# A change to a kernel

A Trainium2 kernel in raw Bass. Each change is traced through the code before it is run; then its result is given, and at the end why.

## The inputs

From the reference program:

~~~python
D_MODEL = 1024
BATCH = 1
SEQ = 512
DEPTH = 1
N_META = 16
BLOCK_Q = 128
EPS = 1e-6
NEG_INF = -1e30
SSM_WIDTH = D_MODEL // 2
SSM_GROUP = 16
SSM_GROUPS = SSM_WIDTH // SSM_GROUP
SSM_STATE = 64
DT_MIN = 1e-3
DT_MAX = 1e-1
ATT_HEADS = 4
QK_DIM = 64
V_DIM = 2 * QK_DIM
ATT_WIDTH = ATT_HEADS * V_DIM
QK_COLS = ATT_HEADS * 2 * QK_DIM
IN_COLS = SSM_WIDTH + 2 * QK_COLS + ATT_WIDTH + 2 * D_MODEL
SPLITS = (SSM_WIDTH,
          SSM_WIDTH + QK_COLS,
          SSM_WIDTH + 2 * QK_COLS,
          SSM_WIDTH + 2 * QK_COLS + ATT_WIDTH,
          SSM_WIDTH + 2 * QK_COLS + ATT_WIDTH + D_MODEL)
D_FF = ((8 * D_MODEL // 3 + 127) // 128) * 128
CONV_W = 3
DEPTH_2 = 2
CHUNK = 64
D_MIX = D_MODEL
GROUP_W = D_MIX // 4
NORM_EPS = 1e-6
MASK_VALUE = -1e30
GATE_FLOOR = 1e-20
A_KERNEL = 31
B_HEADS = 4
B_DK = GROUP_W // B_HEADS
B_DV = GROUP_W // B_HEADS
C_HEADS = 4
C_HEADDIM = GROUP_W // C_HEADS
C_GROUPS = 2
C_STATE = 128
C_CONV = 4
D_HEADS = 4
D_Q_RANK = 256
def setup_inputs(seed=0):
    out = dict(first_inputs(seed))
    for name, value in second_inputs(seed + 1).items():
        if name != "x":
            out[name + "_2"] = value
    return out
def setup_inputs(seed=0):
    import zlib
    import numpy as np
    out = dict(_drawn_inputs(seed))
    spreads = {}
    factors = {'ssm_a_re': 8.0,
     'ssm_a_im': 2.803,
     'ssm_log_dt': 2.808,
     'ssm_b_re': 3.942,
     'ssm_b_im': 3.935,
     'ssm_c_re': 3.981,
     'ssm_c_im': 3.941,
     'ssm_glu_b': 8.0,
     'q_norm_g': 4.218,
     'k_norm_g': 4.335,
     'subln_g': 3.981,
     'conv_b': 6.959,
     'post_norm_g_2': 3.042,
     'a_dw_b_2': 4.817,
     'a_ln_g_2': 8.0,
     'a_ln_b_2': 8.0,
     'a_pw_b_2': 5.95,
     'b_norm_g_2': 6.365,
     'c_norm_g_2': 3.848,
     'd_qa_g_2': 8.0,
     'd_kva_g_2': 8.0}
    for name, (base, spread) in spreads.items():
        noise = np.random.default_rng([zlib.crc32(name.encode()), seed]).standard_normal(out[name].shape)
        drawn = base * np.exp(spread * noise) if base else spread * noise
        out[name] = jnp.asarray(drawn.astype(out[name].dtype))
    for name, factor in factors.items():
        out[name] = (out[name] * factor).astype(out[name].dtype)
    return out
~~~

## The kernel

This version passes the check below. Parts that the changes do not touch are left out, as marked.

~~~python
from contextlib import ExitStack
import numpy as np
import concourse.bass as bass
from concourse import mybir
F32 = mybir.dt.float32
I32 = mybir.dt.int32
ACT = mybir.ActivationFunctionType
ALU = mybir.AluOpType
AX = mybir.AxisListType
P = 128
D = 1024
KD = D // P
NMETA = 16
SEQ = 512
T = SEQ + NMETA
H = T // 2
# ... lines 17 to 21 left out
HEADS = 4
# ... lines 23 to 28 left out
NB4 = T // 4
S5A, S5B = 11, 12
QKR = 96
VEC1 = [("g1", 8), ("qg", 1), ("kg", 1), ("d", 4), ("glub", 4), ("g2", 8), ("cw0", NFF), ("cw1", NFF), ("cw2", NFF),
# ... lines 33 to 39 stand in the diff
    for name, n in table:
        out[name] = (at, at + n)
        at += n
# ... lines 43 to 45 left out
CC, NCC = columns(CONSTS)
# ... lines 47 to 54 left out
NSW = 2048
SWQ, SWR, SWK, SWV, SWP = 0, 768, 1024, 1280, 1536
# ... lines 57 to 59 left out
    def __call__(self, name, add=1):
# ... lines 61 to 64 left out
def build(nc, a, out):
    with ExitStack() as ctx:
        def sb(name, shape, dt=F32):
            return ctx.enter_context(nc.sbuf_tensor(name, shape, dt))
        SEMS = {}
# ... lines 70 to 72 left out
        PS = [ctx.enter_context(nc.psum_tensor(f"PS{p}", [P, 2, 512], F32)) for p in range(4)]
        for b in range(8):
            sem(f"ba{b}")
# ... lines 76 to 87 left out
        for name in ("par_in", "cst_in", "sc_far", "g_full", "ones_in", "eps_ready", "v_zero", "v_ready", "s5_dt", "ys_gelu",
                     "out_done", "dve_step", "act_step", "pool_step", "sq_ready", "rms_root", "hn_ready", "s5_x", "s5_ph",
                     "s5_ph_free", "s5_s", "s5_s_free", "s5_y", "trig_arg", "trig", "s5_in", "bb_raw", "bb", "cc", "s5_bt", "dk",
                     "toep_z", "toep_k", "toep", "x_again", "qk_sq", "qk_root", "qk_n", "sc_ready", "ex_ready", "w_comb", "wt_ready",
# ... lines 92 to 99 stand in the diff
        HN = sb("HN", [P, KD, T])
        R = sb("R", [P, T])
        PJ = sb("PJ", [P, NPROJ, T])
        V = sb("V", [P, 5, 512])
# ... lines 104 to 106 left out
        def c(name, lo=0, n=None, rows=P):
            s, e = CC[name]
            return cst[0:rows, s + lo:e if n is None else s + lo + n]
# ... lines 110 to 174 left out
        PJ2 = PJ[:].rearrange("p a b -> p (a b)")[:, 0:NPROJ * SEQ].rearrange("p (a b) -> p a b", a=NPROJ)
        HNf = HN[:].rearrange("p a b -> p (a b)")
        XK = X[:, :, NMETA:T]
        SW = V[:].rearrange("p a b -> p (a b)")[:, 0:NSW]
# ... lines 179 to 215 left out
        KRR = R[:, 0:SEQ]
# ... lines 217 to 229 left out
        CQ = PJ2[:, 18:20, :]
        WD = PJ2[:, 17:19, :].rearrange("p a b -> p (a b)").rearrange("p (a b c) -> p a b c", a=2, b=4)
        BT = PJ2[:, 17:19, :].rearrange("p a b -> p (a b)").rearrange("p (t c) -> p t c", t=4)
        QR = PJ2[:, 20:24, :]
        KF = PJ2[:, 24:28, :]
        rr = slice(64, QKR)
        def bank(b):
            return PS[b // 2][:, b % 2, :]
        def ps(p):
            return PS[p][:].rearrange("p a b -> p (a b)")
        def halves(p, rows=P):
# ... lines 241 to 276 left out
        def _(pe):
# ... lines 278 to 283 left out
                if counted:
                    n.base[f"free{p}"] = n.base.get(f"free{p}", 0) + 1
            def slot(k):
# ... lines 287 to 300 stand in the diff
                s, value = n.now("hn_ready")
                pe.wait_ge(s, value - (KD - 1 - b))
            pe.wait_ge(SEMS["ones_in"], 16)
            norm_sum()
            def proj(k, p, first=False):
                slot(k % 4)
                put(p)
                for h in range(2):
                    for b in range(KD):
                        if first and h == 0:
                            chunk_in(b)
                        ins = mm(PS[p][:, h, 0:H], ring[:, k % 4, b * P:b * P + P], HN[:, b, h * H:h * H + H],
# ... lines 313 to 349 left out
                    ins = nc.tensor.transpose(ps(p)[:, x * P:x * P + P], BB[:, g // 2, 8 * (g % 2) + x, :], c("ident"))
# ... lines 351 to 435 left out
                    ins = nc.tensor.transpose(o, WC[0:rows, t % 2, k0:k0 + P], c("ident", 0, rows, rows))
# ... lines 437 to 487 left out
                    ins = nc.tensor.transpose(ps(h)[:, t * P:t * P + rows], OR[0:rows, h * 5 + t, :], c("ident", 0, rows, rows))
# ... lines 489 to 503 left out
            for i in range(2):
                for k in range(WSLOTS):
                    s = (2 + k) % 4
                    slot(s)
                    for x in range(2):
                        p = 2 * (k % 2) + x
                        put(p)
                        for h in range(2):
                            for b in range(4):
                                src = PJ[:, (8 + b) if x == 0 else (4 + b), h * H:h * H + H]
                                ins = mm(PS[p][:, h, 0:H], ring[:, s, (4 * x + b) * P:(4 * x + b) * P + P], src,
# ... lines 515 to 519 left out
            for i in range(2):
                for k in range(WSLOTS):
# ... lines 522 to 524 left out
                    for h in range(2):
                        for b in range(KD):
                            ins = mm(PS[k][:, h, 0:H], ring[:, s, b * P:b * P + P], PJ[:, 12 + b, h * H:h * H + H],
                                     start=(b == 0), stop=(b == KD - 1))
# ... lines 529 to 535 stand in the diff
                    slot(s)
                    put(k)
                    for h in range(2 if k % 2 == 0 else 1):
                        for b in range(KD):
                            dst = PS[k][:, h, 0:257] if k % 2 == 0 else PS[k][:, 0, :]
                            src = HN[:, b, 14 + 257 * h:271 + 257 * h] if k % 2 == 0 else HN[:, b, NMETA:T]
# ... lines 542 to 567 left out
            def take(b):
                s, uses = n.now(f"bf{b}")
                if uses:
                    pe.wait_ge(s, uses)
                n(f"bf{b}")
            turned = [0]
            for l in range(LAYERS):
                take(0)
                for k in range(KD):
                    pe.wait_ge(*n("sq_ready"))
# ... lines 578 to 580 left out
                def part(j, lo=0, hi=KD):
# ... lines 582 to 585 left out
                    for i in range(lo, hi):
                        if j == 0:
                            chunk_in(i)
                        ins = mm(bank(b), ring[:, r, i * P:i * P + P], HN[:, i, 0:SEQ], start=(i == 0), stop=(i == KD - 1))
                        if i == 0:
                            freed(ins, (r - 1) % WSLOTS)
                    if hi == KD:
                        ins.then_inc(SEMS[f"ba{b}"], 1)
                def half(i):
                    part(10 + i // 2, 4 * (i % 2), 4 * (i % 2) + 4)
                def d_sums():
                    pe.wait_ge(*n("d_tok"))
                    take(2)
                    for b in range(2):
                        ins = mm(bank(2), c("ones"), SQD[:, b, :], start=(b == 0), stop=(b == 1))
                    ins.then_inc(SEMS["ba2"], 1)
# ... lines 602 to 618 stand in the diff
                        take(b)
                        mm(bank(b)[0:64], SW[:, hk:hk + 64], CK, start=True, stop=True).then_inc(SEMS[f"ba{b}"], 1)
                def d_values():
                    for x in range(2):
                        take(2 + x)
                        for t in (2 * x, 2 * x + 1):
                            ins = mm(bank(2 + x)[:, (t % 2) * 256:(t % 2) * 256 + 256], CK[:, t * P:t * P + P], SW[:, SWV:SWV + 256],
                                     start=True, stop=True)
                        ins.then_inc(SEMS[f"ba{2 + x}"], 1)
                def d_score(h, t):
                    b = 2 + t % 2
                    take(b)
                    mm(bank(b)[:, 0:t * P + P], QF[0:QKR, h, t * P:t * P + P], KF[0:QKR, h, 0:t * P + P],
                       start=True, stop=True).then_inc(SEMS[f"bd{b}"], 1)
                def d_turn(t):
# ... lines 634 to 638 left out
                        ins = nc.tensor.transpose(bank(4)[:, b * P:b * P + P], SD[:, t, b * P:b * P + P], c("ident"))
                    ins.then_inc(SEMS["d_tr"], 1)
# ... lines 641 to 646 left out
                def d_out():
                    pe.wait_ge(*n("d_mul"))
# ... lines 649 to 651 left out
                            ins = nc.tensor.transpose(bank(2 + cc)[:, t * P:t * P + P], OD[:, t, cc * P:cc * P + P], c("ident"))
                        ins.then_inc(SEMS[f"bd{2 + cc}"], 1)
                def b_diag():
                    pe.wait_ge(*n("b_mul"))
                    for cc in range(2):
                        take(6 + cc)
                        mm(bank(6 + cc), c("pair64"), MB[:, cc, :], start=True, stop=True).then_inc(SEMS[f"bd{6 + cc}"], 1)
                def b_level(i):
# ... lines 660 to 662 left out
                    for x in range(8):
                        cc, t = x // 4, x % 4
                        for hh in range(2):
# ... lines 666 to 669 left out
                            if x == 7:
                                ins.then_inc(SEMS[f"bd{6 + hh}" if i < 4 else f"ba{6 + hh}"], 1)
                def b_values():
                    pe.wait_ge(*n("b_tok"))
                    for x in range(2):
# ... lines 675 to 677 left out
                            ins = nc.tensor.transpose(bank(6 + x)[:, y * P:y * P + P], PJ2[:, 4 + cc, t * P:t * P + P], c("ident"))
                        ins.then_inc(SEMS[f"ba{6 + x}"], 1)
                def b_keys():
                    pe.wait_ge(*n("b_mul"))
                    for x in range(2):
# ... lines 683 to 685 left out
                            ins = nc.tensor.transpose(bank(6 + x)[:, y * P:y * P + P], BK[:, cc, t * P:t * P + P], c("ident"))
                        ins.then_inc(SEMS[f"ba{6 + x}"], 1)
# ... lines 688 to 711 left out
                def b_sums():
                    pe.wait_ge(*n("b_tok"))
                    for cc in range(2):
                        take(4 + cc)
                        mm(bank(4 + cc), c("pair64"), SQB[:, cc, :], start=True, stop=True).then_inc(SEMS[f"ba{4 + cc}"], 1)
# ... lines 717 to 736 left out
                def c_decay():
                    pe.wait_ge(*n("c_mul"))
                    for h in range(4):
                        take(2 + h)
                        mm(bank(2 + h), c("sel4", h * P, P, 4), AC4[0:4, :], start=True, stop=True).then_inc(SEMS[f"ba{2 + h}"], 1)
# ... lines 742 to 753 left out
                            ins = nc.tensor.transpose(bank(b0 + x)[:, y * P:y * P + P], PJ2[:, src + cc, t * P:t * P + P], c("ident"))
# ... lines 755 to 762 left out
                def c_states():
                    pe.wait_ge(*n("c_mul"))
                    pe.wait_ge(*n("c_tok"))
# ... lines 766 to 772 left out
                def c_out():
                    pe.wait_ge(*n("c_mul", 2))
# ... lines 775 to 786 left out
                def c_sums():
                    pe.wait_ge(*n("c_tok"))
                    for g in range(2):
                        take(4 + g)
                        mm(bank(4 + g), c("ones"), SQC[:, g, :], start=True, stop=True).then_inc(SEMS[f"ba{4 + g}"], 1)
                part(0)
                part(1)
                part(2)
                part(3)
# ... lines 796 to 805 stand in the diff
                d_query(2)
                d_query(3)
                part(7)
# ... lines 809 to 813 left out
                pe.wait_ge(*n("d_tok"))
# ... lines 815 to 894 left out
                take(2)
                for i in range(KD):
                    j = NPROJ + i
                    slot(j % WSLOTS)
                    take(j % 2)
                    for x, src in enumerate((24, 25, 26, 27, 20, 21, 22, 23)):
                        if i == 0 and x % 2 == 0:
                            pe.wait_ge(*n("y_done"))
                        b = src - 20
                        ins = mm(bank(j % 2), ring[:, j % WSLOTS, b * P:b * P + P], PJ2[:, src, :], start=(x == 0), stop=(x == KD - 1))
# ... lines 905 to 914 stand in the diff
            n = Tally("act", act, SEMS)
            af = nc.scalar.activation
# ... lines 917 to 919 left out
            def mark(name):
                act.drain().then_inc(SEMS[name], 1)
# ... lines 922 to 924 left out
            def norm(src, ready, nb=2, width=H):
                log_exp()
                for k in range(KD):
                    ready(k)
                    af(HN[:, k, 0:nb * width], src[:, k, :], ACT.Square).then_inc(SEMS["sq_ready"], 1)
                root(nb, width)
            def root(nb=2, width=H):
# ... lines 932 to 934 left out
                af(R[:, 0:nb * width], R[:, 0:nb * width], ACT.Exp, scale=-0.5).then_inc(SEMS["rms_root"], 1)
# ... lines 936 to 938 left out
            for k in range(KD):
                act.wait_ge(SEMS[f"x_in{k}"], 16)
                af(HN[:, k, :], X[:, k, :], ACT.Square).then_inc(SEMS["sq_ready"], 1)
# ... lines 942 to 948 left out
            af(DK.rearrange("p a (i n) -> p a i n", i=4),
               MG[:, :, 4].rearrange("p (i a) -> p a i", a=4).unsqueeze(3).broadcast_to([P, 4, 4, NB4]),
               ACT.Copy).then_inc(SEMS["dk"], 1)
            log_exp()
            def evac1(name, dst):
                p = BANK[name]
                act.wait_ge(*n(f"act_full{p}"))
                af(two(PJ[:, dst, :]), halves(p), ACT.Copy).then_inc(SEMS[f"free{p}"], 1)
# ... lines 957 to 959 left out
            def sqroot(name, j):
                p = BANK[name]
                act.wait_ge(*n(f"act_full{p}"))
                af(two(RT[:, j, :]), halves(p), ACT.Ln, bias=epsc[:, 0:1], scale=1.0 / 64).then_inc(SEMS[f"free{p}"], 1)
                step(act.drain())
                af(RT[:, j, :], RT[:, j, :], ACT.Exp, scale=-0.5).then_inc(SEMS["qk_root"], 1)
# ... lines 966 to 1009 left out
            for a_ in range(4):
                for r in range(2):
                    p = BANK[f"x{a_}{'ri'[r]}"]
                    act.wait_ge(*n(f"act_full{p}"))
                    af(two(XS[:, a_, r, :]), halves(p), ACT.Copy).then_inc(SEMS[f"free{p}"], 1)
# ... lines 1015 to 1041 left out
            for k in range(2):
                act.wait_ge(*n(f"act_full{k}"))
                af(two(PJ[:, 12 + k, :]), halves(k), ACT.Tanh, scale=0.5).then_inc(SEMS[f"free{k}"], 1)
            def queries(h):
                af(QS[:, :], PJ[:, h + 4, :], ACT.Copy)
                af(KS[:, :], PJ[:, h + 8, :], ACT.Copy).then_inc(SEMS["qst"], 1)
# ... lines 1048 to 1052 left out
            def gate(k, h):
                act.wait_ge(*n("g_full"))
                af(PJ[:, 12 + k, h * H:h * H + H], PS[h][:, 1, 0:H], ACT.Tanh, scale=0.5).then_inc(SEMS[f"g_free{h}"], 1)
# ... lines 1056 to 1063 left out
            def turned(t):
# ... lines 1065 to 1068 left out
                af(WT[0:NMETA, 0, 0:rows], PS[3][0:NMETA, 1, 0:rows], ACT.Copy).then_inc(SEMS["wt_ready"], 1)
            def weighed(h, t):
# ... lines 1071 to 1074 left out
                af(OR[0:rows, h * 5 + t, :], PS[1][0:rows, 0, 0:P], ACT.Copy, scale=rs).then_inc(SEMS["free1"], 1)
# ... lines 1076 to 1110 left out
            af(st[:, OS:OS + 5 * HEADS], st[:, OS:OS + 5 * HEADS], ACT.Exp, scale=-0.5).then_inc(SEMS["o_root"], 1)
            gate(15, 1)
            for h in range(HEADS):
                act.wait_ge(*n(f"act_full{h}"))
                af(PJ[:, h + 4, 0:NMETA], ps(h)[:, 0:NMETA], ACT.Copy, scale=lamc[:, 6:7])
                af(PJ[:, h + 4, NMETA:T], ps(h)[:, P:P + SEQ], ACT.Copy, scale=lamc[:, 6:7]).then_inc(SEMS[f"free{h}"], 1)
            for m in range(4):
                act.wait_ge(*n(f"act_full{m}"))
                af(two(TH[:, m, :]), halves(m), ACT.Tanh, scale=0.5, bias=glub2[:, m:m + 1]).then_inc(SEMS["glu_th"], 1)
            log_exp()
            for i in range(2):
                for k in range(WSLOTS):
                    act.wait_ge(*n("h_ready"))
                    af(HN[:, i * 4 + k, :], X[:, i * 4 + k, :], ACT.Square).then_inc(SEMS["sq_ready"], 1)
            root()
            nc.scalar.preload_act_table_set("gelu_apprx_tanh_and_others")
            for i in range(NFF // 2):
                for m in range(2):
                    act.wait_ge(*n(f"act_full{2 * m}"))
                    af(FA[:, :].rearrange("p (a b) -> p a b", a=2), PS[2 * m][:, :, 0:257], ACT.Copy).then_inc(SEMS["ffa"], 1)
# ... lines 1131 to 1135 left out
            def full(b):
                act.wait_ge(*n(f"ba{b}"))
            def released(ins, b):
                ins.then_inc(SEMS[f"bf{b}"], 1)
            for l in range(LAYERS):
                log_exp()
                for k in range(KD):
                    if l == 0:
                        act.wait_ge(SEMS["x1_ready"], k // 2 + 1)
                    else:
                        act.wait_ge(*n(f"x2_{'eo'[k % 2]}"))
                    af(HN[:, k, 0:SEQ], XK[:, k, :], ACT.Square).then_inc(SEMS["sq_ready"], 1)
                full(0)
                ins = af(R[:, 0:SEQ], bank(0), ACT.Ln, bias=epsc[:, 0:1], scale=1.0 / D)
                released(ins, 0)
                step(act.drain())
                af(R[:, 0:SEQ], R[:, 0:SEQ], ACT.Exp, scale=-0.5).then_inc(SEMS["rms_root"], 1)
                def evac(j, dst, func=ACT.Copy):
                    full(j % 2)
                    released(af(PJ2[:, dst, :], bank(j % 2), func, scale=1.0 if func == ACT.Copy else 0.5), j % 2)
                def evac_sq(j, dst, x):
                    full(j % 2)
                    af(SQD[:, x, :], bank(j % 2), ACT.Square)
                    released(af(PJ2[:, dst, :], bank(j % 2), ACT.Copy), j % 2)
                def evac_gate(j, dst, x):
# ... lines 1161 to 1172 stand in the diff
                    x = SD[:, t, 0:t * P + P]
                    af(x, x, ACT.Exp, bias=sd[:, t:t + 1], scale=-1.0, accum_out=sd[:, 4 + t:5 + t])
                    mark("d_ex")
                def d_turned(t):
                    act.wait_ge(*n("d_tr"))
                    af(WD[:, t % 2, 0:t + 1, :], bank(4)[:, 0:t * P + P].rearrange("p (a b) -> p a b", b=P), ACT.Copy)\
                        .then_inc(SEMS["d_wt"], 1)
                def b_rect(i):
                    m = 1 << i
                    act.wait_ge(SEMS["b_zero"], 1)
                    full(6)
                    full(7)
                    for b in range(P // (2 * m)):
                        r0 = 2 * m * b
                        ins = af(BS[r0:r0 + m, :, :, r0 + m:r0 + 2 * m],
                                 PS[3][r0:r0 + m].rearrange("p h (x q) -> p h x q", x=8)[:, :, :, m * b:m * b + m], ACT.Copy)
                    released(ins, 6)
                    mark("bf7")
                    mark("b_act")
                def c_tanh(m):
                    act.wait_ge(*n("c_dve"))
                    af(PJ2[:, 10 + m, :], CX[:, m % 3, :], ACT.Tanh).then_inc(SEMS["c_th"], 1)
                evac_sq(0, 18, 0)
# ... lines 1196 to 1202 stand in the diff
                full(3)
                released(af(RD[:, 1, :], bank(3), ACT.Ln, bias=epsc[:, 0:1], scale=1.0 / P), 3)
                step(act.drain())
                af(RD[:, :, :], RD[:, :, :], ACT.Exp, scale=-0.5).then_inc(SEMS["d_root"], 1)
                evac(4, 6)
                evac(5, 7)
                act.wait_ge(*n("c_dve"))
# ... lines 1210 to 1218 stand in the diff
                af(LB[:, 4:6], LB[:, 4:6], ACT.Tanh, scale=0.5).then_inc(SEMS["b_act"], 1)
                evac(6, 8, ACT.Tanh)
                query(2)
                query(3)
                evac(7, 9, ACT.Tanh)
                mark("a_act")
                for g in range(2):
                    for x in range(2):
                        b = 4 + 2 * g + x
                        full(b)
                        released(af(KF[0:64, 2 * g + x, :], bank(b)[0:64], ACT.Copy), b)
                for x in range(2):
                    full(2 + x)
                    released(af(VD[:, 2 * x:2 * x + 2, :].rearrange("p a b -> p (a b)"), bank(2 + x), ACT.Copy), 2 + x)
# ... lines 1233 to 1238 left out
                for h in range(HEADS):
# ... lines 1240 to 1266 left out
                    if h == 2:
# ... lines 1268 to 1271 left out
                        af(RA, RA, ACT.Exp, scale=-0.5).then_inc(SEMS["a_act"], 1)
# ... lines 1273 to 1293 left out
                    if h == 2:
                        c_tanh(1)
                        act.wait_ge(*n("a_dve"))
                        af(SQA[:, :, :], CA[:, :, :], ACT.Tanh, scale=0.5).then_inc(SEMS["a_act"], 1)
# ... lines 1298 to 1319 left out
                act.wait_ge(*n("c_dve"))
                af(WCOL[:, :, :], WCOL[:, :, :], ACT.Exp).then_inc(SEMS["c_act"], 1)
                evac_gate(23, 27, 3)
                mark("gate_th")
                act.wait_ge(*n("c_dve"))
                af(DD[:, :, :], DD[:, :, :], ACT.Exp).then_inc(SEMS["c_act"], 1)
                act.wait_ge(*n("b_dve"))
                af(SQB[:, :, :], ACC[:, :, :], ACT.Square).then_inc(SEMS["b_tok"], 1)
                act.wait_ge(*n("g_used"))
# ... lines 1329 to 1334 left out
                af(RB[:, :, :], RB[:, :, :], ACT.Exp, scale=-0.5).then_inc(SEMS["b_act"], 1)
                evac_gate(25, 25, 1)
                mark("gate_th")
                act.wait_ge(*n("g_used"))
                evac_gate(26, 22, 2)
                log_exp()
                act.wait_ge(*n("c_dve"))
                af(SQC[:, :, :], YC[:, :, :], ACT.Square).then_inc(SEMS["c_tok"], 1)
# ... lines 1343 to 1346 left out
                af(RC[:, :, :], RC[:, :, :], ACT.Exp, scale=-0.5).then_inc(SEMS["c_act"], 1)
# ... lines 1348 to 1350 left out
                for i in range(KD):
                    full(i % 2)
                    af(PJ2[:, i, :], bank(i % 2), ACT.Square).then_inc(SEMS["y_sq"], 1)
# ... lines 1354 to 1357 left out
                af(R[:, 0:SEQ], R[:, 0:SEQ], ACT.Exp, scale=-0.5).then_inc(SEMS["rms_root"], 1)
        @block.gpsimd
        def _(pool):
# ... lines 1361 to 1394 left out
            def wide(x, m):
                return x.unsqueeze(1).broadcast_to([QKR - 64, m, SEQ])
            for l in range(LAYERS):
                if l == 0:
                    pool.wait_ge(SEMS["o_norm"], 1)
                    pool.dma_start(PAR2[:, :, :], a["par2"]).then_inc(SEMS["par2_in"], 16)
                    pool.dma_start(SW[:, :], a["small"][0]).then_inc(SEMS["small_in"], 16)
# ... lines 1402 to 1408 stand in the diff
                for h in range(HEADS):
                    pool.wait_ge(*n("d_qe"))
                    tt(QF[rr, h, :], QF[rr, h, :], COS[rr, :], ALU.mult)
                    step(tt(QR[rr, h, :], QR[rr, h, :], SIN[rr, :], ALU.mult))
                    tt(QF[rr, h, :], QF[rr, h, :], QR[rr, h, :], ALU.add).then_inc(SEMS["d_q"], 1)
                pool.wait_ge(*n("d_q", HEADS))
                pool.wait_ge(*n("c_acb"))
                pool.wait_ge(*n("c_x", 6))
                for g in range(2):
                    x = PJ2[:, 14 + g, :].unsqueeze(1).broadcast_to([P, 2, SEQ])
# ... lines 1419 to 1421 left out
                if l + 1 < LAYERS:
                    pool.wait_ge(*n("w2_free"))
                    pool.dma_start(SW[:, :], a["small"][l + 1]).then_inc(SEMS["small_in"], 16)
                for k in range(0, KD, 2):
                    pool.wait_ge(*n("yo"))
                    tt(XK[:, k, :], XK[:, k, :], PJ2[:, 8 + k, :], ALU.add).then_inc(SEMS["x2_e"], 1)
                pool.wait_ge(*n("x2_e", KD // 2))
        @block.vector
        def _(dve):
# ... lines 1431 to 1433 left out
            def link(ins):
                ins.then_inc(SEMS["dve_step"], 1)
                dve.wait_ge(*n("dve_step"))
            def mark(name):
                dve.drain().then_inc(SEMS[name], 1)
            def post(name):
                dve.sem_inc(SEMS[name], 1)
# ... lines 1441 to 1448 left out
            def norm(x, gain, width, t0=0):
                dve.wait_ge(*n("rms_root"))
                for k in range(KD):
                    stt(HN[:, k, 0:width], x[:, k, :], gain(k), R[:, 0:width], ALU.mult, ALU.mult).then_inc(SEMS["hn_ready"], 1)
# ... lines 1453 to 1547 left out
            for a_ in range(4):
                pr, pi = PH[:, a_ % 2, 0, :], PH[:, a_ % 2, 1, :]
                xr, xi = XS[:, a_, 0, :], XS[:, a_, 1, :]
                t0, t1 = T2[:, 0, :], T2[:, 1, :]
# ... lines 1552 to 1582 left out
            def scores(h, t):
# ... lines 1584 to 1587 left out
                for j in range(2):
# ... lines 1589 to 1593 left out
                    stt(SX[0:rows, t % 3, j, 0:main], c("dist", SEQ - P + NMETA - q0, main, rows), slope,
                        PS[2 + j][0:rows, 0, 0:main], ALU.mult, ALU.add).then_inc(SEMS[f"free{2 + j}"], 1)
# ... lines 1596 to 1628 left out
            tt(OR[:, :, :], OR[:, :, :], o.unsqueeze(2).broadcast_to([P, 5 * HEADS, P]), ALU.mult).then_inc(SEMS["o_norm"], 1)
# ... lines 1630 to 1634 left out
            for i in range(2):
                for k in range(WSLOTS):
# ... lines 1637 to 1640 left out
                    stt(g, g, 1.0, halves(p), ALU.add, ALU.mult).then_inc(SEMS[f"free{p}"], 1)
                    dve.wait_ge(*n(f"dve_full{p + 1}"))
                    stt(two(JK2[:, :]), two(PJ[:, m + 20, :]), 1.0, halves(p + 1), ALU.add, ALU.mult)\
# ... lines 1644 to 1646 left out
            post("mix_ready")
            for i in range(2):
                for k in range(WSLOTS):
                    dve.wait_ge(*n(f"dve_full{k}"))
                    if i == 0 and k == 0:
                        dve.wait_ge(SEMS["x_again"], 16 * KD)
# ... lines 1653 to 1658 stand in the diff
                    def col(name):
                        return par1[:, bass.ds(i * 2 + (m + V1[name][0]), 1)]
                    dve.wait_ge(*n("ffa"))
# ... lines 1662 to 1667 left out
                    tt(hid[:, i * 2 + m, :], GL[:, :], PS[2 * m + 1][:, 0, :], ALU.mult).then_inc(SEMS[f"free{2 * m + 1}"], 1)
                    join()
            post("hid_done")
# ... lines 1671 to 1685 left out
            for p in range(4):
                dve.wait_ge(*n(f"dve_full{p}"))
                x = X[:, 2 * p:2 * p + 2, NMETA:T]
                tt(x, x, PS[p][:, :, :], ALU.add).then_inc(SEMS["x1_ready"], 1)
# ... lines 1690 to 1692 left out
            def released(ins, b):
                ins.then_inc(SEMS[f"bf{b}"], 1)
            dve.wait_ge(SEMS["par2_in"], 16)
            for l in range(LAYERS):
# ... lines 1697 to 1702 left out
                dve.wait_ge(*n("d_misc"))
                link(ts(DT4, PJ2[0:4, 16, :], v2(l, "dtb", rows=4), None, ALU.add))
                stt(R[0:4, 0:SEQ], DT4, -1.0, DT4, ALU.mult, ALU.max).then_inc(SEMS["c_dve"], 1)
# ... lines 1706 to 1708 left out
                stt(CK, CK, v2(l, "kvg"), RD[:, 1, :], ALU.mult, ALU.mult).then_inc(SEMS["d_mul"], 1)
                dve.wait_ge(*n("c_act"))
# ... lines 1711 to 1713 left out
                v.tensor_tensor_scan(AC4, c("keep", 0, SEQ, 4), AC4, 0.0, ALU.mult, ALU.add).then_inc(SEMS["c_mul"], 1)
# ... lines 1715 to 1726 left out
                    released(v.tensor_tensor_reduce(SD[:, t, 0:w_], bank(2 + t % 2)[:, 0:w_], c("mlamask", SEQ - w_, w_), 1.0, 3.0e38,
                                                    ALU.add, ALU.min, sd[:, t:t + 1]), 2 + t % 2)
# ... lines 1729 to 1791 left out
                def b_end():
# ... lines 1793 to 1798 left out
                    stt(z, z, 0.5, ACC[:, :, :], ALU.mult, ALU.mult).then_inc(SEMS["y_done"], 1)
# ... lines 1800 to 1820 left out
                def a_end():
# ... lines 1822 to 1824 left out
                    stt(z, z, 0.5, SQA[:, :, :], ALU.mult, ALU.mult).then_inc(SEMS["y_done"], 1)
                def conv(m):
                    dve.wait_ge(*n("c_in"))
# ... lines 1828 to 1840 left out
                def c_gate():
                    dve.wait_ge(*n("gate_th"))
                    z = PJ2[:, 20:22, :]
                    stt(z, GT[0], 1.0, z, ALU.add, ALU.mult).then_inc(SEMS["g_used"], 1)
                def d_gate():
                    dve.wait_ge(*n("gate_th"))
                    z = PJ2[:, 26:28, :]
                    stt(z, GT[1], 1.0, z, ALU.add, ALU.mult).then_inc(SEMS["g_used"], 1)
                dcol, acol = COL[:, :, 0:4], COL[:, :, 4:8]
                def c_seg():
# ... lines 1851 to 1859 left out
                    tt(d16, d16, c("causal").unsqueeze(1).broadcast_to([P, 16, P]), ALU.add).then_inc(SEMS["c_dve"], 1)
                def c_wide():
                    dve.wait_ge(*n("c_act"))
# ... lines 1863 to 1872 left out
                def c_score():
                    dve.wait_ge(*n("c_act"))
# ... lines 1875 to 1892 left out
                def c_outs():
# ... lines 1894 to 1897 left out
                    stt(YC[:, :, :], YC[:, :, :], 0.5, PJ2[:, 20:22, :], ALU.mult, ALU.mult).then_inc(SEMS["c_dve"], 1)
                def c_end():
                    dve.wait_ge(*n("c_act"))
                    for g in range(2):
                        ins = stt(PJ2[:, 20 + g, :], YC[:, g, :], v2(l, "cng", g), RC[:, g, :], ALU.mult, ALU.mult)
                    ins.then_inc(SEMS["y_done"], 1)
# ... lines 1904 to 1927 left out
                if l == 0:
                    dve.wait_ge(SEMS["b_zero"], 1)
# ... lines 1930 to 1994 left out
                c_outs()
                b_end()
# ... lines 1997 to 2002 stand in the diff
                    link(stt(PJ2[:, 9 + k, :], HNY[:, k + 1, :], v2(l, "post", k + 1), R[:, 0:SEQ], ALU.mult, ALU.mult))
                    tt(XK[:, k + 1, :], XK[:, k + 1, :], PJ2[:, 9 + k, :], ALU.add).then_inc(SEMS["x2_o"], 1)
def chunks(w, cols):
    w = w[:, cols]
    return w.reshape(w.shape[0] // P, P, w.shape[1]).transpose(1, 0, 2).reshape(P, -1)
def slices(lo, n):
    return [slice(lo + P * k, lo + P * k + P) for k in range(n)]
def table(spec, values):
    out = np.zeros((P, sum(n for _, n in spec)), np.float32)
# ... lines 2012 to 2018 left out
def layout(x):
    f = {k: np.asarray(v) for k, v in x.items()}
    z = {}
    z["xT"] = np.ascontiguousarray(np.concatenate([f["meta_tokens"], f["x"][0]], 0).T).reshape(KD, P, T)
    w = f["w_in"][0]
    slots = [chunks(w, s) for s in slices(0, 12)]
    wv = w[:, 1536:2048].reshape(KD, P, 512)
    slots += [wv[2 * k:2 * k + 2].transpose(1, 0, 2).reshape(P, 1024) for k in range(4)]
# ... lines 2027 to 2031 left out
    up = f["w_up"][0]
    for a_, b_ in zip(slices(0, NFF), slices(NFF * P, NFF)):
# ... lines 2034 to 2045 stand in the diff
        slots += [chunks(w2, s) for s in slices(c0, 6)]
        for o in (c0 + 772, c0 + 1444, 6 * 256, 512):
            slots += two(o)
        wo2 = f["w_out_2"][l].reshape(4, 256, D)[[2, 0, 1, 3]].reshape(D, D)
        slots += [chunks(wo2, s) for s in slices(0, 8)]
    z["wst"] = np.stack(slots)
    s5w = np.zeros((P, 5, 16, 32), np.float32)
    for k in range(16):
        for g2 in range(2):
# ... lines 2055 to 2057 left out
            s5w[st_, 2, k, ch] = f["ssm_c_re"][0, 2 * k + g2].T
            s5w[st_, 3, k, ch] = f["ssm_c_im"][0, 2 * k + g2].T
        for s_ in range(4):
            for j in range(32):
                s5w[32 * s_ + j, 4, k, j] = f["ssm_d"][0].reshape(-1)[32 * k + j]
    z["s5w"] = s5w.reshape(P, 5, 512)
    def cols(v):
        return v.reshape(-1, P).T
    z["par1"] = table(VEC1, {
        "g1": cols(f["norm1_g"][0]), "qg": np.tile(f["q_norm_g"][0], 2)[:, None], "kg": np.tile(f["k_norm_g"][0], 2)[:, None],
        "d": cols(f["ssm_d"][0].reshape(-1)), "glub": cols(f["ssm_glu_b"][0]), "g2": cols(f["norm2_g"][0]),
        "cw0": cols(f["conv_w"][0, 0]), "cw1": cols(f["conv_w"][0, 1]), "cw2": cols(f["conv_w"][0, 2]),
        "cb": cols(f["conv_b"][0]), "are": cols(f["ssm_a_re"][0].reshape(-1)), "aim": cols(f["ssm_a_im"][0].reshape(-1)),
# ... lines 2071 to 2080 stand in the diff
    mla[:64, SEQ - 64:] = -NEG
    sel4 = np.zeros((P, 4, P))
    for k in range(4):
        sel4[k, k] = 1.0
    invf = np.zeros((P, 1))
    invf[64:96, 0] = np.tile(np.float32(10000.0) ** (-np.arange(0, 32, 2, dtype=np.float32) / np.float32(32)), 2)
    keep = np.ones((P, SEQ))
    keep[:, ::P] = 0.0
    lvl = np.zeros((P, 4, 64))
    for i in range(4):
        for q in range(64):
# ... lines 2092 to 2098 stand in the diff
        pw = f["a_pw_w_2"][l].reshape(2, P, 2, P)
        par = table(VEC2, {
            "pre": cols(f["pre_norm_g_2"][l]), "post": cols(f["post_norm_g_2"][l]),
            "dww": np.concatenate([f["a_dw_w_2"][l], np.zeros((1, 256), np.float32)]).reshape(32, 2, P).transpose(2, 1, 0).reshape(P, 64),
            "dwb": cols(f["a_dw_b_2"][l]), "lng": cols(f["a_ln_g_2"][l]), "lnb": cols(f["a_ln_b_2"][l]), "pwb": cols(f["a_pw_b_2"][l]),
            "lbl": cols(f["b_lb_logits_2"].reshape(-1)), "bng": cols(f["b_norm_g_2"][l]), "ccw": cols(f["c_conv_w_2"][l].reshape(-1)),
            "ccb": cols(f["c_conv_b_2"][l]), "dtb": f["c_dt_bias_2"][l][:, None], "alog": f["c_a_log_2"][l][:, None],
# ... lines 2106 to 2112 stand in the diff
    z["par2"] = np.stack(par2, 1)
    z["pos"] = np.broadcast_to(f["positions_2"].astype(np.int32), (P, SEQ)).copy()
    sgn = np.ones((P, 1))
# ... lines 2116 to 2122 stand in the diff
    return z
def kernel(**inputs):
    import concourse.bacc as bacc
# ... lines 2126 to 2132 left out
    return np.ascontiguousarray(r.results[0]["outT"].reshape(D, SEQ).T)[None]
~~~

## The check

Each version is built for the chip and then run in the instruction-level simulator with its race detector on. The run must end, and the outputs must be finite and agree with the reference within bounds. A version can fail by a data race, a semaphore race, a deadlock, NaN or inf, wrong values, a read of memory that it has not written, or a refusal by the build. The simulator fills memory that was never written with NaN and refuses most reads of bytes that still belong to an earlier tile.

## Change 1, to the kernel above

~~~diff
--- before.py
+++ after.py
@@ -33,7 +33,7 @@
         ("cb", NFF), ("are", 16), ("aim", 16), ("ldt", 16), ("subg", 1), ("lam", 256)]
 VEC2 = [("pre", 8), ("post", 8), ("dww", 2 * (TAPS + 1)), ("dwb", 2), ("lng", 2), ("lnb", 2), ("pwb", 2), ("lbl", 4),
         ("bng", 2), ("ccw", 24), ("ccb", 6), ("dtb", 1), ("alog", 1), ("dsk", 2), ("cng", 2), ("qag", 2), ("kvg", 1), ("isl", 1)]
-CONSTS = [("ident", P), ("ones", P), ("pair64", P), ("mult", 28), ("lvl", 256), ("rot", P), ("dist", T), ("mlamask", SEQ), ("causal", P),
+CONSTS = [("ident", P), ("ones", P), ("pair64", P), ("mult", 28), ("lvl", 256), ("dist", T), ("mlamask", SEQ), ("causal", P),
           ("negslope", HEADS + 1), ("invf", 1), ("sgn", 1), ("sel4", 4 * P), ("keep", SEQ)]
 def columns(table):
     at, out = 0, {}
@@ -92,8 +92,8 @@
                      "o_root", "o_norm", "glu_th", "ys_ready", "mix_ready", "h_ready", "ffa", "ffc", "ffg", "hid_done", "small_in",
                      "b_tok", "a_sq", "gate_th", "c_th", "c_x", "c_acb", "c_cme", "d_root", "d_qe", "d_trig_arg", "d_trig", "d_q",
                      "d_sc", "d_ex", "d_wt", "yo", "y_sq", "pos_in", "qst", "a_act", "a_dve", "a_mul", "b_act", "b_dve", "b_mul",
-                     "b_zero", "c_act", "c_dve", "c_in", "c_mul", "c_tok", "d_kr", "d_misc", "d_mul", "d_tok", "d_tr", "g_used",
-                     "par2_in", "w2_free", "x1_ready", "x2_e", "x2_o", "y_done", "g_free0", "g_free1"):
+                     "b_zero", "c_act", "c_dve", "c_in", "c_mul", "c_tok", "d_misc", "d_mul", "d_tok", "d_tr", "g_used",
+                     "par2_in", "w2_free", "x1_ready", "x2_e", "x2_o", "y_done", "sq_sum", "y_sum", "g_free0", "g_free1"):
             sem(name)
         ring = sb("ring", [P, WSLOTS, 1024])
         X = sb("X", [P, KD, T])
@@ -287,14 +287,16 @@
                 pe.wait_ge(*n(f"w_ready{k}", 16))
             def freed(ins, k):
                 ins.then_inc(SEMS[f"w_free{k}"], 1)
-            def norm_sum(t0=0, halves=2, width=H):
+            def norm_sum(added=0):
                 put(0, False)
-                for h in range(halves):
-                    for k in range(KD):
-                        if h == 0:
-                            pe.wait_ge(*n("sq_ready"))
-                        ins = mm(PS[0][:, h, 0:width], c("ones"), HN[:, k, t0 + h * width:t0 + (h + 1) * width],
-                                 start=(k == 0), stop=(k == KD - 1))
+                for k in range(added, KD):
+                    if k == added and added:
+                        pe.wait_ge(*n("sq_sum"))
+                        n("sq_ready", KD - 1)
+                    else:
+                        pe.wait_ge(*n("sq_ready"))
+                    for h in range(2):
+                        ins = mm(PS[0][:, h, 0:H], c("ones"), HN[:, k, h * H:(h + 1) * H], start=(k == added), stop=(k == KD - 1))
                 ins.then_inc(SEMS["act_full0"], 1)
                 n("hn_ready", KD)
             def chunk_in(b):
@@ -529,7 +531,7 @@
                             if h == 0 and b == 0:
                                 freed(ins, (s - 1) % 4)
                     ins.then_inc(SEMS[f"dve_full{k}"], 1)
-            norm_sum()
+            norm_sum(KD - 2)
             for i in range(NFF // 2):
                 for k in range(WSLOTS):
                     s = (2 + k) % 4
@@ -602,17 +604,17 @@
                     take(3)
                     mm(bank(3), c("ones"), SQD[:, 2, :], start=True, stop=True).then_inc(SEMS["ba3"], 1)
                 def d_query(h):
-                    x, y = (6, 7) if h % 2 == 0 else (2, 3)
+                    x = (6, 7, 2, 3)[h]
                     take(x)
                     for b in range(2):
                         ins = mm(bank(x)[0:QKR], SW[:, SWQ + (2 * h + b) * QKR:SWQ + (2 * h + b + 1) * QKR], CQ[:, b, :],
                                  start=(b == 0), stop=(b == 1))
                     ins.then_inc(SEMS[f"ba{x}"], 1)
-                    take(y)
+                def d_swapped():
+                    take(5)
                     for b in range(2):
-                        ins = mm(bank(y)[64:96], SW[:, SWR + (2 * h + b) * 32:SWR + (2 * h + b + 1) * 32], CQ[:, b, :],
-                                 start=(b == 0), stop=(b == 1))
-                    ins.then_inc(SEMS[f"ba{y}"], 1)
+                        ins = mm(bank(5), SW[:, SWR + b * P:SWR + b * P + P], CQ[:, b, :], start=(b == 0), stop=(b == 1))
+                    ins.then_inc(SEMS["ba5"], 1)
                 def d_keys(g):
                     for x in range(2):
                         b, hk = 4 + 2 * g + x, SWK + (2 * g + x) * 64
@@ -796,10 +798,9 @@
                 d_sums()
                 part(4)
                 part(5)
-                take(4)
-                mm(bank(4), c("rot"), PJ2[:, 16, :], start=True, stop=True).then_inc(SEMS["ba4"], 1)
                 pe.wait_ge(*n("small_in", 16))
                 pe.wait_ge(*n("d_mul"))
+                d_swapped()
                 d_query(0)
                 d_query(1)
                 part(6)
@@ -905,10 +906,9 @@
                         if x == 0:
                             freed(ins, (j - 1) % WSLOTS)
                     ins.then_inc(SEMS[f"ba{j % 2}"], 1)
-                    if i:
-                        pe.wait_ge(*n("y_sq"))
-                        mm(bank(2), c("ones"), PJ2[:, i - 1, :], start=(i == 1), stop=False)
-                pe.wait_ge(*n("y_sq"))
+                pe.wait_ge(*n("y_sum"))
+                mm(bank(2), c("ones"), PJ2[:, KD - 2, :], start=True, stop=False)
+                pe.wait_ge(*n("y_sq", KD))
                 mm(bank(2), c("ones"), PJ2[:, KD - 1, :], start=False, stop=True).then_inc(SEMS["ba2"], 1)
         @block.scalar
         def _(act):
@@ -1161,12 +1161,15 @@
                     full(j % 2)
                     af(GT[x // 2][:, x % 2, :], bank(j % 2), ACT.Tanh, scale=0.5)
                     released(af(PJ2[:, dst, :], bank(j % 2), ACT.Copy), j % 2)
+                def swapped():
+                    full(5)
+                    for h in range(HEADS):
+                        ins = af(QR[rr, h, :], bank(5)[32 * h:32 * h + 32], ACT.Copy, scale=-(QKR ** -0.5))
+                    released(ins, 5)
                 def query(h):
-                    x, y = (6, 7) if h % 2 == 0 else (2, 3)
+                    x = (6, 7, 2, 3)[h]
                     full(x)
                     released(af(QF[0:QKR, h, :], bank(x)[0:QKR], ACT.Copy, scale=-(QKR ** -0.5)), x)
-                    full(y)
-                    released(af(QR[rr, h, :], bank(y)[rr], ACT.Copy, scale=-(QKR ** -0.5)), y)
                     mark("d_qe")
                 def d_exps(t):
                     act.wait_ge(*n("d_sc"))
@@ -1196,7 +1199,9 @@
                 evac_sq(1, 19, 1)
                 evac_sq(2, 17, 2)
                 mark("d_tok")
-                evac(3, 16)
+                full(1)
+                af(PJ2[:, 16, :], bank(1), ACT.Copy)
+                released(af(KRR[rr, :], bank(1)[96:128], ACT.Copy), 1)
                 mark("d_misc")
                 full(2)
                 released(af(RD[:, 0, :], bank(2), ACT.Ln, bias=epsc[:, 0:1], scale=1.0 / 256), 2)
@@ -1210,9 +1215,7 @@
                 step(af(R[0:4, 0:SEQ], R[0:4, 0:SEQ], ACT.Exp, scale=-1.0))
                 af(LB2[0:4, 0:1], v2(l, "alog", rows=4), ACT.Exp)
                 af(R[0:4, 0:SEQ], R[0:4, 0:SEQ], ACT.Ln, bias=epsc[0:4, 2:3]).then_inc(SEMS["c_act"], 1)
-                full(4)
-                released(af(KRR[rr, :], bank(4)[rr], ACT.Copy), 4)
-                mark("d_kr")
+                swapped()
                 query(0)
                 query(1)
                 act.wait_ge(*n("b_dve"))
@@ -1402,7 +1405,6 @@
                     nc.gpsimd.memset(BS[:, :, :, :], 0.0).then_inc(SEMS["b_zero"], 1)
                     pool.wait_ge(SEMS["b_zero"], 1)
                 pool.wait_ge(*n("d_misc"))
-                pool.wait_ge(*n("d_kr"))
                 tt(PJ2[rr, 16, :], PJ2[rr, 16, :], COS[rr, :], ALU.mult)
                 step(tt(KRR[rr, :], KRR[rr, :], SIN[rr, :], ALU.mult))
                 tt(KF[rr, :, :], wide(PJ2[rr, 16, :], HEADS), wide(KRR[rr, :], HEADS), ALU.add)
@@ -1653,6 +1655,12 @@
                     x = two(X[:, i * 4 + k, :])
                     stt(x, halves(k), 0.5, x, ALU.mult, ALU.add).then_inc(SEMS[f"free{k}"], 1)
                     mark("h_ready")
+                    done = i * 4 + k
+                    if done:
+                        dve.wait_ge(*n("sq_ready"))
+                    if done > 1:
+                        link(tt(HN[:, done - 1, :], HN[:, done - 1, :], HN[:, done - 2, :], ALU.add))
+            post("sq_sum")
             norm(X[:, :, :], lambda k: v1("g2", k), T)
             for i in range(NFF // 2):
                 for m in range(2):
@@ -1997,6 +2005,12 @@
                 d_end()
                 c_end()
                 a_end()
+                dve.wait_ge(*n("y_sq"))
+                for k in range(1, KD - 1):
+                    dve.wait_ge(*n("y_sq"))
+                    link(tt(PJ2[:, k, :], PJ2[:, k, :], PJ2[:, k - 1, :], ALU.add))
+                post("y_sum")
+                n("y_sq")
                 dve.wait_ge(*n("rms_root"))
                 for k in range(0, KD, 2):
                     stt(PJ2[:, 8 + k, :], HNY[:, k, :], v2(l, "post", k), R[:, 0:SEQ], ALU.mult, ALU.mult).then_inc(SEMS["yo"], 1)
@@ -2034,12 +2048,14 @@
         slots += [chunks(up, a_), chunks(up, b_)]
     slots += list(f["w_down"][0].reshape(NFF, P, D))
     c0 = 7 * 256
+    swap = np.r_[16:32, 0:16]
     for l in range(LAYERS):
         w2 = f["w_in_2"][l]
         two = lambda o: [chunks(w2, s) for s in slices(o, 2)]
         misc = np.zeros((D, P), np.float32)
         misc[:, 0:4] = w2[:, c0 + 768:c0 + 772]
         misc[:, 64:96] = w2[:, c0 + 1412:c0 + 1444]
+        misc[:, 96:128] = misc[:, 64:96][:, swap]
         slots += two(c0 + 1028) + [chunks(w2, slice(c0 + 1284, c0 + 1412)), chunks(misc, slice(0, P))]
         for o in (0, 256, 3 * 256 + 256, 3 * 256, 3 * 256 + 512):
             slots += two(o)
@@ -2071,10 +2087,6 @@
         "ldt": cols(np.repeat(f["ssm_log_dt"][0], 64)), "subg": f["subln_g"][0][:, None],
         "lam": np.broadcast_to(np.concatenate([f[k][0] for k in ("lam_q1", "lam_k1", "lam_q2", "lam_k2")])[None], (P, 256))})
     r = np.arange(P)[:, None]
-    rot = np.zeros((P, P), np.float32)
-    for k in range(16):
-        rot[64 + 16 + k, 64 + k] = 1.0
-        rot[64 + k, 64 + 16 + k] = 1.0
     dist = r - (np.arange(T)[None] - (SEQ - P + NMETA))
     tri = np.where(r[:64 * 0 + P] <= np.arange(P)[None], 0.0, NEG)
     mla = np.zeros((P, SEQ))
@@ -2092,7 +2104,6 @@
             b, m = q >> i, 1 << i
             lvl[2 * m * b:2 * m * b + m, i, q] = 1.0
     small, par2 = [], []
-    swap = np.r_[16:32, 0:16]
     for l in range(LAYERS):
         qb = f["d_qb_w_2"][l].reshape(2, P, 4, QKR)
         kvb = f["d_kvb_w_2"][l].reshape(P, 4, 2, 64)
@@ -2106,7 +2117,7 @@
             "dsk": cols(np.repeat(f["c_d_2"][l], 64)), "cng": cols(f["c_norm_g_2"][l]), "qag": cols(f["d_qa_g_2"][l]),
             "kvg": cols(f["d_kva_g_2"][l]), "isl": np.full((P, 1), float(l), np.float32)})
         small.append(np.concatenate([
-            qb.transpose(1, 2, 0, 3).reshape(P, -1), qb[..., 64:][..., swap].transpose(1, 2, 0, 3).reshape(P, -1),
+            qb.transpose(1, 2, 0, 3).reshape(P, -1), qb[..., 64:][..., swap].transpose(1, 0, 2, 3).reshape(P, -1),
             kvb[:, :, 0].reshape(P, -1), kvb[:, :, 1].reshape(P, -1), pw.transpose(1, 2, 0, 3).reshape(P, -1)], 1))
         par2.append(par)
     z["small"] = np.stack(small)
@@ -2116,7 +2127,7 @@
     sgn[64:80] = -1.0
     z["cst"] = table(CONSTS, {
         "ident": np.eye(P), "ones": np.ones((P, P)), "pair64": np.kron(np.eye(2), np.ones((64, 64))),
-        "mult": np.broadcast_to(np.r_[0:5, 0:S5B, 0:S5A].astype(np.float32)[None], (P, 28)), "rot": rot, "lvl": lvl.reshape(P, 256),
+        "mult": np.broadcast_to(np.r_[0:5, 0:S5B, 0:S5A].astype(np.float32)[None], (P, 28)), "lvl": lvl.reshape(P, 256),
         "dist": np.where(dist >= 0, dist, -NEG), "mlamask": mla, "causal": tri,
         "negslope": np.broadcast_to(-2.0 ** (-8.0 * np.arange(1, HEADS + 2) / HEADS)[None], (P, HEADS + 1)), "invf": invf, "sgn": sgn,
         "sel4": sel4.reshape(P, 512), "keep": keep})
~~~

### Trace

1. The hunks, in order.
 - CONSTS loses "rot" (128 columns). Semaphore d_kr goes; sq_sum and y_sum come.
 - PE `norm_sum(added)`: k outermost, h inside, PS[0] banks 0 and 1; the second call passes `KD - 2` = 6.
 - PE `d_query`: one bank per head, (6, 7, 2, 3)[h]. `d_swapped` fills bank 5 from SW[SWR...]. The rot matmul on bank 4 goes.
 - PE output norm: one matmul on PJ2[6], one on PJ2[7], bank 2.
 - ACT: `swapped()`, shorter `query`, KRR copied from bank 1 rows 96:128, d_kr gone.
 - Pool: the d_kr wait goes.
 - DVE: in-place running sums over HN, and over PJ2[0..6].
 - Host: misc columns 96:128, order of the swapped q weights, rot removed.

2. norm_sum(0). Each k waits for one sq_ready, then issues h=0 and h=1. Start is at k=0 and stop at k=7. The halves lie in different banks, so the Trainium skill's PSUM page on first_mm clearing a zero region gives no cross-clearing: the region is one bank. The last matmul, k=7 h=1, raises act_full0; matmuls complete in order. This closes.

3. norm_sum(6) on PE. At k=6 it waits on sq_sum, then `n("sq_ready", KD - 1)` moves the PE tally from 8 to 15 without a wait. At k=7 the wait asks for 16. The first norm gave 8 increments (`for k in range(KD)` with x_in) and the second gives 8, so 16 is right. The count is absolute: PE has to step its tally past increments it does not wait for.

4. DVE running sum over HN. After `mark("h_ready")`, done=0 does nothing. done=1 waits once. done=2 waits again and does HN[1] += HN[0]. A middle trip, done=4, makes the fourth wait and does HN[3] += HN[2]. done=7 makes the seventh wait and does HN[6] += HN[5]. Relative to this norm, square k is the (k+1)-th increment, so the trailing pattern is correct: two waits before squares 0 and 1 are touched. `link` orders each add, and `post("sq_sum")` follows the last wait on dve_step.

5. Which values do those waits ask for? sq_ready already stands at 8 from the first norm. The second norm's squares take it to 9..16. HN[1] needs 10, HN[6] needs 15. `n = Tally(...)` is made per engine, and the PE code steps its own tally by hand in step 3 and in `n("hn_ready", KD)`. The printed DVE code has no earlier `n("sq_ready")`: its `norm` waits only on rms_root and raises hn_ready. No `n("sq_ready", KD)` stands before the new loop. On the printed lines the seven waits therefore ask for 1..7, all below 8. The Tally body and part of the DVE program are left out, so an earlier advance cannot be excluded.

6. Effect of waiting for 1..7. At done=1 the DVE raises h_ready; ACT then starts `af(HN[:, 1, :], X[:, 1, :], ACT.Square)`. At done=2 the DVE drains, raises h_ready, passes its wait at 2 at once, and runs the add that reads HN[0] and HN[1] and writes HN[1]. Nothing in the DVE program orders that behind ACT's squares of blocks 0 and 1. `mark` orders DVE before ACT, not the reverse. The dve_full waits come from PE matmuls on PJ and ring, which do not depend on the squares. The race is between an ACT write and a DVE read and write of the same SBUF bytes. It recurs up to HN[6].

7. y_sum. y_sq starts at 0 and rises 8 per layer. DVE waits once, then for k=1..6: values 1..7, adding through PJ2[6]. A bare `n("y_sq")` makes 8, so layer 1 begins at 9. PE waits y_sum, takes PJ2[6] with start, then waits `n("y_sq", KD)` = 8 or 16 and adds PJ2[7]. All eight squares are covered. This site shows the manual tally step that the HN site does not show.

8. Swapped query. SWR = 768, two blocks of 128 end at SWK = 1024. Host order (1,0,2,3) gives [P, b, h, 32], so output row 32h+i belongs to head h. ACT reads bank(5)[32h:32h+32] and writes partitions 64..95, starts 0/32/64/96 and 64, all quadrant starts. One release of bank 5 follows the fourth copy on ACT's FIFO queue. PE and ACT both put swapped before query(0). `mark("d_qe")` drains after both QF and QR. The order closes.

9. Query banks. Heads 2 and 3 take banks 2 and 3, which d_sums filled and ACT releases in the d_root passages before query(2). d_keys later takes 4..7; bank 4 loses one take, one ba4 and one bf4 together, so the tallies stay paired. No cycle appears.

10. Key rotation. rot gave out[64+k] = in[80+k] and the reverse; misc columns 96:128 hold the same swap of columns 64:96, so bank 1 rows 96:128 equal the old result. KRR is in R and is now written earlier. R's readers in the DVE norm finish before hn_ready, which PE waits on before ba1, so the overwrite is ordered. Pool waits d_misc, whose drain follows both copies, which replaces d_kr. R[0:4] work uses other partitions.

11. Weighing. The swap, the bank moves and the y_sq sum hold in the printed code. The HN sum rests on an absolute count, and nothing printed moves the DVE tally past the first eight increments. If no hidden line does so, the waits are open on every schedule, and unordered ACT/DVE access to HN[0..6] is the first fault met, before any wrong value reaches the output. The forecast is a data race, with the left-out DVE lines as the main doubt.

Verdict before the run: it fails with a data race (chance of passing: 24 in 100).

### Result

The version failed with a data race.

~~~text
RaceCondition: Single-core race (core 0)
READ(HN) without proper synchronization with prior op WRITE(HN) which is Activation instruction #288, but this READ is only synchronized with Activation instructions through #286.
Prior Instruction I-5271 : ACT Activation wait:S[h_ready]>=2 out=[dt.float32@HN_set+528:[[4224, 128], [1, 528]]] in=[dt.float32@X_set+528:[[4224, 128], [1, 528]], 0, 1, 0] func=ActivationFunctionType.Square  update:S[sq_ready]++1
Current Instruction I-6950 : DVE TensorTensor wait:S[sq_ready]>=2 out=[dt.float32@HN_set+528:[[4224, 128], [1, 528]]] in=[dt.float32@HN_set+528:[[4224, 128], [1, 528]], dt.float32@HN_set:[[4224, 128], [1, 528]]] op=AluOpType.add  update:S[dve_step]++1
~~~

## Trying a fix

Steps 5 and 6 found this fault. The current DVE TensorTensor carries S[sq_ready]>=2, reads HN at offset 528 (block 1), and is ordered only through Activation #286; the square is #288. The repair must advance the DVE tally by KD once, before the first wait.

~~~diff
--- before.py
+++ after.py
@@ -1657,4 +1657,6 @@
                     mark("h_ready")
                     done = i * 4 + k
+                    if done == 0:
+                        n("sq_ready", KD)
                     if done:
                         dve.wait_ge(*n("sq_ready"))
~~~

The seven waits become 9..15, so the add into HN[1] waits for 10 and the add into HN[6] for 15. ACT needs only h_ready marks raised before each wait, so no cycle appears. PE keeps its own tally, and the y_sq counts already step by eight per layer. The remaining risk is a fault hidden behind this one, in the earlier KRR write, the bank 5 copies or left-out lines. Chance of passing: 87 in 100.

The patched version passed the check.

The pass confirms the full patched version in the simulator; it was not run on a chip. The patch cures the fault: each add now waits for the squares it reads. It takes back no part of the change. The step could equally stand once, right after `post("mix_ready")`. The swap, bank and `y_sq` hunks passed only together, so none is proven alone.

## Why change 1 failed

A wait built from a per-engine tally asks for an absolute count, so an engine that joins a semaphore late must first step its tally past the earlier increments. The rule comes from the code. Before the change the DVE did not touch these squares: its first access to `HN` in this norm followed `rms_root`, which ACT raises after the PE sum.

A chip would be exposed too: the Trainium skill's architecture page says engines run in parallel, synchronize only through semaphores, and that unsynced access to one memory is a real hazard. Wrong sums there are possible (not run).

The trace in hindsight. The forecast of a data race was right. Step 5 decided it and step 6 followed it to the pair of instructions in the message; both hold. Step 5 left a doubt over left-out DVE lines and the Tally body. The value 2 on the second DVE wait settles it: no earlier line had advanced the tally. The patched version keeps the swap, bank and `y_sq` changes, which steps 7 to 10 closed, and its pass agrees with them.

To carry over. When an engine must wait for a later increment of a semaphore whose earlier increments it did not wait for, and wait values come from a per-engine absolute tally, check that this engine's tally is stepped past those earlier increments.
